# A change to a kernel

A Trainium2 kernel in Tile. Each change is traced through the code before it is run; then its result is given, and at the end why.

## The inputs

From the reference program:

~~~python
D_MODEL = 1024
BATCH = 1
SEQ = 256
DEPTH = 2
N_MIXERS = 2
N_CONV_LAYERS = (DEPTH + 1) // 2
N_ATTN_LAYERS = DEPTH // 2
D_FF = 2816
CONV_WIDTH = 31
N_HEADS = 16
HEAD_DIM = D_MODEL // N_HEADS
D_ATTN = N_HEADS * HEAD_DIM
BLOCK_Q = 128
RMS_EPS = 1e-6
LN_EPS = 1e-5
kernel_name = "macaron_conv_stickbreaking_hybrid"
_first_inputs = setup_inputs
_narrow_inputs = setup_inputs
_drawn_inputs = setup_inputs
def setup_inputs(seed: int = 0) -> dict:
    key = jax.random.key(seed)
    ks = jax.random.split(key, 16)
    f32 = jnp.float32
    nrm = lambda k, shape, scale: jax.random.normal(k, shape, f32) * scale
    return {
        "x": jax.random.normal(ks[0], (BATCH, SEQ, D_MODEL), f32),
        "norm_g": 1.0 + nrm(ks[1], (DEPTH, 3, D_MODEL), 0.01),
        "final_g": 1.0 + nrm(ks[2], (D_MODEL,), 0.01),
        "ffn_w_in": nrm(ks[3], (DEPTH, 2, D_MODEL, 2 * D_FF), D_MODEL ** -0.5),
        "ffn_w_out": nrm(ks[4], (DEPTH, 2, D_FF, D_MODEL), D_FF ** -0.5),
        "conv_w_pw1": nrm(ks[5], (N_CONV_LAYERS, D_MODEL, 2 * D_MODEL), D_MODEL ** -0.5),
        "conv_b_pw1": nrm(ks[6], (N_CONV_LAYERS, 2 * D_MODEL), 0.01),
        "conv_w_dw": nrm(ks[7], (N_CONV_LAYERS, CONV_WIDTH, D_MODEL), CONV_WIDTH ** -0.5),
        "conv_b_dw": nrm(ks[8], (N_CONV_LAYERS, D_MODEL), 0.01),
        "conv_ln_g": 1.0 + nrm(ks[9], (N_CONV_LAYERS, D_MODEL), 0.01),
        "conv_ln_b": nrm(ks[10], (N_CONV_LAYERS, D_MODEL), 0.01),
        "conv_w_pw2": nrm(ks[11], (N_CONV_LAYERS, D_MODEL, D_MODEL), D_MODEL ** -0.5),
        "conv_b_pw2": nrm(ks[12], (N_CONV_LAYERS, D_MODEL), 0.01),
        "attn_w_qkv": nrm(ks[13], (N_ATTN_LAYERS, D_MODEL, 3 * D_ATTN), D_MODEL ** -0.5),
        "attn_w_o": nrm(ks[14], (N_ATTN_LAYERS, D_ATTN, D_MODEL), D_ATTN ** -0.5),
    }
def setup_inputs(seed=0):
    import zlib
    import numpy as np
    out = dict(_first_inputs(seed))
    spreads = {}
    factors = {'norm_g': 4.982,
     'final_g': 31.096,
     'conv_b_pw1': 8.0,
     'conv_b_dw': 14.248,
     'conv_ln_g': 38.644,
     'conv_ln_b': 40.73,
     'conv_b_pw2': 28.108}
    for name, (base, spread) in spreads.items():
        noise = np.random.default_rng([zlib.crc32(name.encode()), seed]).standard_normal(out[name].shape)
        drawn = base * np.exp(spread * noise) if base else spread * noise
        out[name] = __import__('jax').numpy.asarray(drawn.astype(out[name].dtype))
    for name, factor in factors.items():
        out[name] = (out[name] * factor).astype(out[name].dtype)
    return out
def setup_inputs(seed=0):
    out = dict(_narrow_inputs(seed))
    wider = {'final_g': 6.31, 'conv_ln_g': 5.26, 'conv_ln_b': 5.12, 'conv_b_pw2': 5.22}
    for name, times in wider.items():
        mean = out[name].mean()
        out[name] = (mean + times * (out[name] - mean)).astype(out[name].dtype)
    return out
def setup_inputs(seed=0):
    import zlib
    import numpy as np
    out = dict(_drawn_inputs(seed))
    spreads = {}
    factors = {}
    for name, (base, spread) in spreads.items():
        noise = np.random.default_rng([zlib.crc32(name.encode()), seed]).standard_normal(out[name].shape)
        drawn = base * np.exp(spread * noise) if base else spread * noise
        out[name] = __import__('jax').numpy.asarray(drawn.astype(out[name].dtype))
    for name, factor in factors.items():
        out[name] = (out[name] * factor).astype(out[name].dtype)
    return out
~~~

## The kernel

This version passes the check below.

~~~python
from contextlib import ExitStack
import concourse.bass as bass
import concourse.tile as tile
from concourse import mybir
from concourse.masks import make_identity
from concourse._compat import with_exitstack
F32 = mybir.dt.float32
F32R = mybir.dt.float32r
BF16 = mybir.dt.bfloat16
AF = mybir.ActivationFunctionType
ALU = mybir.AluOpType
P = 128
D = 1024
KD = D // P
T = 2
DFF = 2816
NJ = DFF // 256
TAPS = 31
HEADS = 16
NPAIR = HEADS // 2
RMS_EPS = 1e-6
LN_EPS = 1e-5
NEG = -1.0e30
PAD = 224
@with_exitstack
def trunk_kernel(
    ctx: ExitStack,
    tc: tile.TileContext,
    x, norm_g, final_g, ffn_w_in, ffn_w_out,
    conv_w_pw1, conv_b_pw1, conv_w_dw, conv_b_dw, conv_ln_g, conv_ln_b,
    conv_w_pw2, conv_b_pw2, attn_w_qkv, attn_w_o,
    out,
):
    nc = tc.nc
    first_pool = ctx.enter_context(tc.tile_pool(name="first_pool", bufs=1))
    ring = ctx.enter_context(tc.tile_pool(name="ring", bufs=6))
    operands = ctx.enter_context(tc.tile_pool(name="operands", bufs=1))
    rawp = ctx.enter_context(tc.tile_pool(name="rawp", bufs=3))
    acts = ctx.enter_context(tc.tile_pool(name="acts", bufs=1))
    const = ctx.enter_context(tc.tile_pool(name="const", bufs=1))
    wk = ctx.enter_context(tc.tile_pool(name="wk", bufs=2))
    ps_u = ctx.enter_context(tc.tile_pool(name="ps_u", bufs=2, space=bass.MemoryType.PSUM))
    ps_t = ctx.enter_context(tc.tile_pool(name="ps_t", bufs=2, space=bass.MemoryType.PSUM))
    ps_v = ctx.enter_context(tc.tile_pool(name="ps_v", bufs=1, space=bass.MemoryType.PSUM))
    xt = [acts.tile([P, D], F32, name=f"x{t}") for t in range(T)]
    xv = x[0].rearrange("(t p) d -> t p d", p=P)
    ov = out[0].rearrange("(t p) d -> t p d", p=P)
    nc.gpsimd.memset(first_pool.tile([P, PAD], F32, name="pad"), 0.0)
    xT = operands.tile([P, T, KD, 2, P], F32R, name="xT")
    NG, NV = 48, 16 + 8
    grow = const.tile([NG, P], F32, name="grow")
    nc.scalar.dma_start(grow, norm_g.rearrange("i j (k p) -> (i j k) p", p=P))
    ident = const.tile([P, P], F32, name="ident")
    make_identity(nc, ident)
    vrow = const.tile([NV, P], F32, name="vrow")
    gvec = const.tile([P, NG], F32, name="gvec")
    vec = const.tile([P, NV], F32, name="vec")
    def load_rows_T(dst, src, n):
        ps = ps_t.tile([P, 512], F32, tag="tr", name="pst_vec")
        nc.tensor.transpose(ps[:, :n], src, ident[:n, :n])
        nc.vector.tensor_copy(dst, ps[:, :n])
    def load_vecs():
        r0 = 0
        for src in (
            conv_b_pw1.rearrange("i (k p) -> (i k) p", p=P),
            conv_b_dw.rearrange("i (k p) -> (i k) p", p=P),
        ):
            n = src.shape[0]
            load(vrow[r0 : r0 + n, :], src)
            r0 += n
        load_rows_T(vec, vrow, NV)
    B1, BD = 0, 16
    wd = const.tile([P, TAPS], F32, name="wd")
    wq = const.tile([P, 32, 8], F32, name="wq")
    ind = const.tile([P, 32], F32, name="ind")
    def load(dst, src):
        tc.keep_in_program_order(nc.sync.dma_start(dst, src))
    def load_conv_consts():
        load_vecs()
        nc.vector.tensor_reduce(
            ind, ident.rearrange("p (c i) -> p c i", i=4), axis=mybir.AxisListType.X, op=ALU.add
        )
        for dst, src in ((fg, conv_ln_g), (lnb, conv_ln_b)):
            load(dst, src[0:1, :].broadcast_to([P, D]))
        wrow = wk.tile([TAPS, P], F32, tag="sg", name="wrow")
        load(wrow, conv_w_dw[0, :, :P])
        ps = ps_t.tile([P, 512], F32, tag="tr", name="pst_wd")
        nc.tensor.transpose(ps[:, :TAPS], wrow, ident[:TAPS, :TAPS])
        nc.vector.tensor_copy(wd, ps[:, :TAPS])
        for b in range(2):
            rows = wk.tile([P, 4, 32], F32, tag="sg", name="rows")
            nc.gpsimd.memset(rows, 0.0)
            cols = slice(512 * b, 512 * b + 512)
            for m in range(8):
                i = 0 if m else 1
                load(
                    rows[16 * m : 16 * m + 16, i:, :],
                    conv_w_dw[0, 4 * m + i - 1 : 4 * m + 3, cols].rearrange("i (g c) -> g i c", c=32),
                )
            rowc = wk.tile([P, 32, 4], F32, tag="rowc", name="rowc")
            nc.gpsimd.tensor_copy(rowc, rows.rearrange("p i c -> p c i"))
            ps = ps_t.tile([P, 512], F32, tag="tr", name="pst_wq")
            nc.tensor.transpose(ps[:, :P], rowc.rearrange("p c i -> p (c i)"), ident)
            nc.vector.tensor_copy(
                wq[:, 16 * b : 16 * b + 16, :], ps[:, :P].rearrange("p (m g) -> p g m", g=16)
            )
    half = const.tile([P, 1], F32, name="half")
    nc.gpsimd.memset(half, -0.5)
    warm = const.tile([P, 1], F32, name="warm")
    nc.scalar.activation(warm, half, AF.Sigmoid)
    fg = const.tile([P, D], F32, name="fg")
    lnb = const.tile([P, D], F32, name="lnb")
    maskn = const.tile([P, P], BF16, name="maskn")
    identb = const.tile([P, P], BF16, name="identb")
    uid = [0]
    def nm(s):
        uid[0] += 1
        return f"{s}_{uid[0]}"
    def split(hi, lo, src, eng=None, copy=nc.scalar.copy):
        copy(hi, src)
        (eng or nc.vector).tensor_tensor(lo, src, hi.bitcast(F32), op=ALU.subtract)
    def load_w(src, shape, pieces=2):
        raw = rawp.tile([P, *shape], F32, tag="raw", name=nm("raw"))
        hi = ring.tile([P, *shape], F32R, tag="hi", name=nm("hi"))
        lo = ring.tile([P, *shape], F32R, tag="lo", name=nm("lo"))
        for c, s in enumerate(src):
            nc.sync.dma_start(raw[:, :, c, :], s)
        step = shape[0] // pieces
        for a in range(0, shape[0], step):
            ks = slice(a, a + step)
            split(hi[:, ks], lo[:, ks], raw[:, ks])
        return hi, lo
    def load_pairs(w, c0, c1, n, **kw):
        wv = w.rearrange("(k p) n -> p k n", p=P)
        return [
            load_w([wv[:, 4 * h : 4 * h + 4, c : c + n] for c in (c0, c1)], [4, 2, n], **kw) for h in range(2)
        ]
    def load_rows(w, k0, **kw):
        wv = w.rearrange("(k p) n -> p k n", p=P)
        hi, lo = load_w([wv[:, k0 : k0 + 2, :]], [2, 1, D], **kw)
        return hi[:, :, 0, :], lo[:, :, 0, :]
    def mm3(ps, lh, ll, rh, rl, start, stop):
        nc.tensor.matmul(ps, lh, rh, start=start, stop=False)
        nc.tensor.matmul(ps, lh, rl, start=False, stop=False)
        nc.tensor.matmul(ps, ll, rh, start=False, stop=stop)
    def rstd_of(ssum, scale, eps, name):
        v = wk.tile([P, 1], F32, tag="v1", bufs=4, name=nm("var"))
        nc.gpsimd.tensor_scalar(v, ssum, scale, eps, op0=ALU.mult, op1=ALU.add)
        r = wk.tile([P, 1], F32, tag=name, bufs=2, name=nm(name))
        nc.gpsimd.tensor_tensor(r, v, half, op=ALU.pow)
        return r
    def rms_stats(t):
        sq = wk.tile([P, D], F32, tag="sc4", name=nm("sq"))
        ss = wk.tile([P, 1], F32, tag="ss", bufs=4, name=nm("ss"))
        nc.scalar.activation(sq, xt[t], AF.Square, accum_out=ss)
        return rstd_of(ss, 1.0 / D, RMS_EPS, f"rstd{t}")
    def turn_x(t, q):
        ps = ps_t.tile([P, 4, P], F32, tag="tr", name=nm("ptr"))
        for i in range(4):
            k = 4 * q + i
            nc.tensor.transpose(ps[:, i, :], xt[t][:, k * P : (k + 1) * P], ident)
        return ps
    def gain(ps, gi, q):
        xg = wk.tile([P, 4, P], F32, tag="B", bufs=4, name=nm("xg"))
        g = gvec[:, gi * 8 + 4 * q : gi * 8 + 4 * q + 4]
        nc.vector.tensor_tensor(xg, ps, g.unsqueeze(2).broadcast_to([P, 4, P]), op=ALU.mult)
        return xg
    def operand(t):
        return xT[:, t, :, 0, :], xT[:, t, :, 1, :]
    def split_x(t, q, xg):
        h, l = operand(t)
        split(h[:, 4 * q : 4 * q + 4, :], l[:, 4 * q : 4 * q + 4, :], xg)
    def boundary(t, gi):
        for q in range(2):
            split_x(t, q, gain(turn_x(t, q), gi, q))
        return *operand(t), rms_stats(t)
    def u_step(ps, t, k, units):
        h, l = operand(t)
        wh, wl = units[k // 4]
        mm3(ps, h[:, k, :], l[:, k, :], wh[:, k % 4], wl[:, k % 4], k == 0, k == KD - 1)
    def u_mm(t, units, between=None, at=2):
        ps = ps_u.tile([P, 512], F32, tag="u", name=nm("psu"))
        for k in range(KD):
            u_step(ps, t, k, units)
            if between is not None and k == at:
                between()
        return ps
    def u_cm(units):
        wts = [(h[:, k, :], l[:, k, :]) for h, l in units for k in range(h.shape[1])]
        ps = ps_u.tile([P, T, 2, P], F32, tag="u", name=nm("psc"))
        for k, (h, l) in enumerate(wts):
            last = k == KD - 1
            if not last:
                nc.tensor.matmul(ps, h, xT[:, :, k, :, :], start=k == 0, stop=False)
            nc.tensor.matmul(ps[:, :, 0, :], l, xT[:, :, k, 0, :], start=False, stop=False)
            if last:
                nc.tensor.matmul(ps, h, xT[:, :, k, :, :], start=False, stop=True)
        u = wk.tile([P, T, P], F32, tag="A", bufs=10, name=nm("u"))
        nc.scalar.copy(u, ps[:, :, 1, :])
        nc.vector.tensor_tensor(u, ps[:, :, 0, :], u, op=ALU.add)
        return u
    def row_rstd(hTs):
        pr = ps_t.tile([P, T, P], F32, tag="tr", name=nm("pr"))
        for t in range(T):
            rb = wk.tile([P, P], F32, tag="A", bufs=10, name=nm("rb"))
            nc.gpsimd.tensor_copy(rb, hTs[t][2].broadcast_to([P, P]))
            nc.tensor.transpose(pr[:, t, :], rb, ident)
        rrow = acts.tile([P, T, P], F32, tag="rrow", name=nm("rrow"))
        nc.vector.tensor_copy(rrow, pr)
        return rrow
    def ffn(i, f, gi, hTs, next_gi, first=None, start=None, hook=None, final=False):
        w_in, w_out = ffn_w_in[i, f], ffn_w_out[i, f]
        act, aT = {}, {}
        def gate(t, j, ps):
            rstd = hTs[t][2]
            s = wk.tile([P, 256], F32, tag="A", bufs=10, name=nm("s"))
            nc.scalar.activation(s, ps[:, 0:256], AF.Sigmoid, scale=rstd)
            p = wk.tile([P, 256], F32, tag="A", bufs=10, name=nm("p"))
            nc.vector.scalar_tensor_tensor(p, ps[:, 0:256], rstd, s, op0=ALU.mult, op1=ALU.mult)
            a = wk.tile([P, 256], F32, tag="A", bufs=10, name=nm("a"))
            nc.vector.scalar_tensor_tensor(a, ps[:, 256:512], rstd, p, op0=ALU.mult, op1=ALU.mult)
            act[t, j] = a
        def A(t, j):
            a = act.pop((t, j))
            pt = ps_t.tile([P, 2, P], F32, tag="tr", name=nm("ptr"))
            for q in range(2):
                nc.tensor.transpose(pt[:, q, :], a[:, q * P : (q + 1) * P], ident)
            ah = operands.tile([P, 2, P], F32R, tag="H", bufs=4, name=nm("ah"))
            al = operands.tile([P, 2, P], F32R, tag="L", bufs=4, name=nm("al"))
            split(ah, al, pt)
            aT[t, j] = [ah[:, q, :] for q in range(2)], [al[:, q, :] for q in range(2)]
        def C(j, units, rrow):
            hs, ls = [], []
            for q in range(2):
                for c in range(2):
                    u = u_cm([w[:, :, c, q * P : (q + 1) * P] for w in unit] for unit in units)
                    if c == 0:
                        nc.vector.tensor_tensor(u, u, rrow, op=ALU.mult)
                        a = wk.tile([P, T, P], F32, tag="A", bufs=10, name=nm("s"))
                        nc.scalar.activation(a, u, AF.Sigmoid)
                        nc.vector.tensor_tensor(a, a, u, op=ALU.mult)
                        nc.gpsimd.tensor_tensor(a, a, rrow, op=ALU.mult)
                    else:
                        nc.vector.tensor_tensor(a, a, u, op=ALU.mult)
                ah = operands.tile([P, T, P], F32R, tag="H", bufs=4, name=nm("ah"))
                al = operands.tile([P, T, P], F32R, tag="L", bufs=4, name=nm("al"))
                split(ah, al, a)
                hs.append(ah)
                ls.append(al)
            for t in range(T):
                aT[t, j] = [h[:, t, :] for h in hs], [l[:, t, :] for l in ls]
        def V(t, j, unit, qs=(0, 1)):
            ah, al = aT[t, j]
            wh, wl = unit
            order = [(0, 0), (0, 1), (1, 0), (1, 1)]
            if j == NJ - 1:
                order = [(0, 0), (1, 0), (0, 1), (1, 1)]
            for q, n in order:
                if q not in qs:
                    continue
                ns = slice(n * 512, (n + 1) * 512)
                mm3(
                    pv[t][n], ah[q], al[q], wh[:, q, ns], wl[:, q, ns],
                    j == 0 and q == 0, j == NJ - 1 and q == 1,
                )
        def end(t):
            for n in range(2):
                ns = slice(n * 512, (n + 1) * 512)
                nc.vector.scalar_tensor_tensor(
                    xt[t][:, ns], pv[t][n], 0.5, xt[t][:, ns], op0=ALU.mult, op1=ALU.add
                )
            if final:
                sq = wk.tile([P, D], F32, tag="sc4", name=nm("sq"))
                ss = [wk.tile([P, 1], F32, tag="ss", bufs=4, name=nm("ss")) for _ in range(2)]
                for n in range(2):
                    ns = slice(n * 512, (n + 1) * 512)
                    nc.scalar.activation(sq[:, ns], xt[t][:, ns], AF.Square, accum_out=ss[n])
                    nc.vector.tensor_tensor(xt[t][:, ns], xt[t][:, ns], fg[:, ns], op=ALU.mult)
                s0 = wk.tile([P, 1], F32, tag="v1", bufs=4, name=nm("s0"))
                nc.gpsimd.tensor_scalar(s0, ss[0], 1.0 / D, RMS_EPS, op0=ALU.mult, op1=ALU.add)
                v = wk.tile([P, 1], F32, tag="v1", bufs=4, name=nm("var"))
                nc.gpsimd.tensor_scalar(v, ss[1], 1.0 / D, s0, op0=ALU.mult, op1=ALU.add)
                rstd = wk.tile([P, 1], F32, tag="rstd0", name=nm("rstd"))
                nc.gpsimd.tensor_tensor(rstd, v, half, op=ALU.pow)
                o = wk.tile([P, D], F32, tag="sc4", name=nm("o"))
                nc.vector.tensor_scalar(o[:, :512], xt[t][:, :512], rstd, None, op0=ALU.mult)
                nc.sync.dma_start(ov[t][:, :512], o[:, :512])
                nc.scalar.activation(o[:, 512:], xt[t][:, 512:], AF.Copy, scale=rstd)
                nc.scalar.dma_start(ov[t][:, 512:], o[:, 512:])
                return None
            return boundary(t, next_gi)
        lead = start(gate) if start else 1
        pv = [
            [ps_v.tile([P, 512], F32, tag=f"v{t}{n}", name=nm("psv")) for n in range(2)]
            for t in range(T)
        ]
        outs, vus = [None, None], []
        for j in range(NJ):
            if j == 0 and first:
                units = first
            elif not start or j >= lead:
                units = load_pairs(w_in, 256 * j, DFF + 256 * j, 256, pieces=2 if j else 4)
            if j == 0 or j >= lead:
                vus += [load_rows(w_out, 2 * c) for c in range(len(vus), j + 1)]
            if j == lead:
                rrow = row_rstd(hTs)
            if j < lead:
                if not start:
                    for t in range(T):
                        gate(t, j, u_mm(t, units))
                for t in range(T):
                    A(t, j)
            else:
                C(j, units, rrow)
            if j == NJ - 1:
                V(0, j - 1, vus[j - 1])
                V(1, j - 1, vus[j - 1], (0,))
                V(0, j, vus[j])
                outs[0] = end(0)
                V(1, j - 1, vus[j - 1], (1,))
                V(1, j, vus[j])
                outs[1] = end(1)
            elif j:
                for t in range(T):
                    V(t, j - 1, vus[j - 1])
            if j == 5 and hook:
                hook()
        return outs
    def conv(hTs, next_gi, next_w):
        H = TAPS
        SW = H - 3 + T * P
        acc = [
            operands.tile([P, T * P], F32, tag="HL"[k // 4], bufs=4, name=nm("acc")) for k in range(KD)
        ]
        up, sks, wbs, vunits = [], {}, [], []
        units = {}
        def fetch(srcs, shape):
            raw = rawp.tile([P, *shape], F32, tag="raw", name=nm("raw"))
            for c, src in enumerate(srcs):
                nc.sync.dma_start(raw[:, :, c, :], src)
            return [raw, shape]
        def cast(unit):
            raw, shape = unit
            hi = ring.tile([P, *shape], F32R, tag="hi", name=nm("hi"))
            lo = ring.tile([P, *shape], F32R, tag="lo", name=nm("lo"))
            for k in range(shape[0]):
                split(hi[:, k], lo[:, k], raw[:, k])
            unit[:] = hi, lo
        def fetch_chunk(w, c0, c1, h):
            wv = w.rearrange("(k p) n -> p k n", p=P)
            return fetch([wv[:, 4 * h : 4 * h + 4, c : c + 2 * P] for c in (c0, c1)], [4, 2, 2 * P])
        def fetch_in(e, h):
            units.setdefault(e, []).append(fetch_chunk(conv_w_pw1[0], 2 * e * P, D + 2 * e * P, h))
        def fetch_out(c):
            wv = conv_w_pw2[0].rearrange("(k p) n -> p k n", p=P)
            vunits.append(fetch([wv[:, 2 * c : 2 * c + 2, :]], [2, 1, D]))
        pending = []
        def finish():
            if pending:
                pending.pop()()
        def U(e, t, *todo, at=2):
            def between():
                finish()
                for f, *args in todo:
                    f(*args)
            ps = u_mm(t, units[e], between=between, at=at)
            vg = wk.tile([P, 4, P], F32, tag="B", bufs=4, name=nm("vg"))
            nc.scalar.activation(vg, ps, AF.Copy, scale=hTs[t][2])
            def gate():
                pt = ps_t.tile([P, 4, P], F32, tag="tr", name=nm("ptr"))
                for q in range(4):
                    nc.tensor.transpose(pt[:, q, :], vg[:, q, :], ident)
                for q, k in enumerate((2 * e, 2 * e + 1)):
                    s = wk.tile([P, P], F32, tag="sg", name=nm("sg"))
                    nc.scalar.activation(s, pt[:, 2 + q, :], AF.Sigmoid, bias=vec[:, B1 + 8 + k : B1 + 9 + k])
                    nc.vector.scalar_tensor_tensor(
                        up[k][:, H + t * P : H + (t + 1) * P],
                        pt[:, q, :], vec[:, B1 + k : B1 + k + 1], s, op0=ALU.add, op1=ALU.mult,
                    )
                    if e == 3:
                        shifted(k, *((0, SW - P), (SW - P, SW))[t])
                    elif t == T - 1 and k:
                        shifted(k, 0, SW)
            pending.append(gate)
        def weights(e):
            wb = ring.tile([P, 2, 32, 32], F32, tag=("hi", "lo")[e % 2], name=nm("wb"))
            for i in range(2) if e else (1,):
                k = 2 * e + i
                nc.vector.tensor_tensor(
                    wb[:, i],
                    ind.unsqueeze(1).broadcast_to([P, 32, 32]),
                    wq[:, 4 * k : 4 * k + 4, :].rearrange("p g m -> p (g m)").unsqueeze(2)
                    .broadcast_to([P, 32, 32]),
                    op=ALU.mult,
                )
            wbs.append(wb)
        def shifted(k, a, b):
            if k not in sks:
                sks[k] = wk.tile([P, 4, SW], F32, tag="sk", bufs=5, name=nm("sk"))
            for g in range(4):
                v = up[k][32 * g : 32 * g + 32, a:b]
                (nc.scalar if k == 7 else nc.sync).dma_start(
                    sks[k][:, g, a:b], bass.AP(tensor=v.tensor, offset=v.offset, ap=[v.ap[0], [1, 4], [1, b - a]])
                )
        def taps(k, tb, nt, pool, tag):
            wb, sk = wbs[k // 2][:, k % 2], sks[k]
            pc = pool.tile([P, nt * P], F32, tag=tag, name=nm("pc"))
            for m in range(8):
                for g in range(4):
                    c = 4 * m + tb * P
                    nc.tensor.matmul(
                        pc[32 * g : 32 * g + 32, :], wb[:, 8 * g + m, :], sk[:, g, c : c + nt * P],
                        start=m == 0, stop=m == 7,
                    )
                if m == 3:
                    finish()
            nc.scalar.activation(
                acc[k][:, tb * P : (tb + nt) * P], pc, AF.Identity, bias=vec[:, BD + k : BD + k + 1]
            )
        def taps_dve(a, b):
            for tau in range(a, b):
                src, w = up[0][:, tau + 1 : tau + 1 + T * P], wd[:, tau : tau + 1]
                if tau == 0:
                    nc.vector.tensor_scalar(acc[0], src, w, vec[:, BD : BD + 1], op0=ALU.mult, op1=ALU.add)
                else:
                    nc.vector.scalar_tensor_tensor(acc[0], src, w, acc[0], op0=ALU.mult, op1=ALU.add)
        stats, pls, ms = {}, {}, {}
        def norm_in(t, q):
            if t not in stats:
                stats[t] = wk.tile([P, 2, 6], F32, tag="st", name=nm("st"))
            pl = ps_v.tile([P, 4, P], F32, tag=f"v{t}{q}", name=nm("pl"))
            for i in range(4):
                nc.tensor.transpose(pl[:, i, :], acc[4 * q + i][:, t * P : (t + 1) * P], ident)
            nc.vector.bn_stats(stats[t][:, q, :], pl.rearrange("p k c -> p (k c)"))
            pls[t, q] = pl
        def norm(t):
            st = stats[t]
            mv = wk.tile([P, 2], F32, tag="mv", name=nm("mv"))
            nc.vector.bn_aggr(mv, st.rearrange("p a b -> p (a b)"))
            rstd = rstd_of(mv[:, 1:2], 1.0, LN_EPS, "lnr")
            ms[t] = []
            for q in range(2):
                qs = slice(512 * q, 512 * q + 512)
                pl = pls[t, q].rearrange("p k c -> p (k c)")
                z = wk.tile([P, 512], F32, tag="B", bufs=4, name=nm("z"))
                m = wk.tile([P, 512], F32, tag="B", bufs=4, name=nm("m"))
                nc.vector.scalar_tensor_tensor(
                    z, pl, mv[:, 0:1], fg[:, qs], op0=ALU.subtract, op1=ALU.mult
                )
                nc.vector.scalar_tensor_tensor(z, z, rstd, lnb[:, qs], op0=ALU.mult, op1=ALU.add)
                nc.scalar.activation(m, z, AF.Sigmoid)
                nc.vector.tensor_tensor(m, z, m, op=ALU.mult)
                ms[t].append(m)
        def turn(t, q):
            pt = ps_t.tile([P, 4, P], F32, tag="tr", name=nm("ptr"))
            for i in range(4):
                nc.tensor.transpose(pt[:, i, :], ms[t][q][:, i * P : (i + 1) * P], ident)
            ks = slice(4 * q, 4 * q + 4)
            split(xT[:, t, ks, 0, :], xT[:, t, ks, 1, :], pt)
        def out_mm(t, n, *todo):
            ns = slice(n * 512, (n + 1) * 512)
            pv = ps_v.tile([P, 512], F32, tag=f"v{t}{n}", name=nm("psv"))
            for k in range(KD):
                wh, wl = vunits[k // 2]
                mm3(
                    pv, xT[:, t, k, 0, :], xT[:, t, k, 1, :], wh[:, k % 2, 0, ns], wl[:, k % 2, 0, ns],
                    k == 0, k == KD - 1,
                )
                if k == 0:
                    for f, *args in todo:
                        f(*args)
            nc.vector.tensor_tensor(xt[t][:, ns], pv, xt[t][:, ns], op=ALU.add)
        for _ in range(KD):
            up.append(wk.tile([P, H + T * P], F32, tag="A", bufs=10, name=nm("up")))
            nc.gpsimd.memset(up[-1][:, :H], 0.0)
        outs, nxt = [], []
        E = mybir.EngineType
        with tc.manual_schedule(engines={E.PE, E.SP, E.Activation, E.DVE}):
            fetch_in(0, 0)
            fetch_in(0, 1)
            fetch_in(1, 0)
            for unit in units[0]:
                cast(unit)
            fetch_in(1, 1)
            fetch_in(2, 0)
            U(0, 0, (cast, units[1][0]))
            fetch_in(2, 1)
            U(0, 1, (cast, units[1][1]))
            fetch_in(3, 0)
            U(1, 0, (weights, 0), (cast, units[2][0]), (taps_dve, 0, 5))
            fetch_in(3, 1)
            b2 = wk.tile([P, D], F32, tag="sc4", name="b2")
            nc.sync.dma_start(b2, conv_b_pw2[0:1, :].broadcast_to([P, D]))
            U(1, 1, (cast, units[2][1]), (taps_dve, 5, 10))
            fetch_out(0)
            U(2, 0, (weights, 1), (cast, units[3][0]), (taps_dve, 10, 13))
            fetch_out(1)
            taps(1, 0, T, ps_v, "v11")
            taps_dve(13, 19)
            U(2, 1, (cast, units[3][1]), (taps_dve, 19, 22))
            fetch_out(2)
            taps_dve(22, 28)
            U(3, 0, (weights, 2), (cast, vunits[0]), (cast, vunits[1]))
            fetch_out(3)
            nxt.append(fetch_chunk(next_w, 0, DFF, 0))
            taps(2, 0, T, ps_v, "v01")
            taps_dve(28, TAPS)
            taps(3, 0, T, ps_v, "v11")
            weights(3)
            taps(4, 0, 1, ps_v, "v01")
            cast(vunits[2])
            taps(5, 0, 1, ps_v, "v11")
            for t in range(T):
                nc.vector.tensor_tensor(xt[t], xt[t], b2, op=ALU.add)
            taps(6, 0, 1, ps_v, "v01")
            taps(7, 0, 1, ps_v, "v11")
            U(3, 1, (norm_in, 0, 0), (norm_in, 0, 1), (norm, 0), (cast, vunits[3]), at=0)
            nxt.append(fetch_chunk(next_w, 0, DFF, 1))
            taps(4, 1, 1, ps_u, "u")
            turn(0, 0)
            taps(5, 1, 1, ps_u, "u")
            turn(0, 1)
            cast(nxt[0])
            out_mm(0, 0)
            taps(6, 1, 1, ps_u, "u")
            norm_in(1, 0)
            taps(7, 1, 1, ps_u, "u")
            out_mm(0, 1, (norm_in, 1, 1), (norm, 1))
            for q in range(2):
                turn(1, q)
            cast(nxt[1])
            out_mm(1, 0)
            outs.append(boundary(0, next_gi))
            out_mm(1, 1)
        outs.append(boundary(1, next_gi))
        return outs, nxt
    def attention(hTs, next_gi):
        scale = 1.0 / 8.0
        wv = attn_w_qkv[0].rearrange("(k p) (c n) -> p k c n", p=P, c=3)
        nc.gpsimd.memset(maskn, 0.0)
        nc.gpsimd.affine_select(
            out=maskn, in_=maskn, compare_op=ALU.is_gt, fill=NEG, base=0, pattern=[[-1, P]], channel_multiplier=1
        )
        make_identity(nc, identb)
        W0, W1 = P + 1, 2 * P + 1
        WS = W0 + W1
        ones = wk.tile([P, WS], F32, tag="sk", bufs=5, name="ones")
        nc.gpsimd.memset(ones, 0.0)
        nc.gpsimd.memset(ones[:, P : P + 1], 1.0)
        nc.gpsimd.memset(ones[:, WS - 1 : WS], 1.0)
        nbs = []
        for i in range(2):
            nb = wk.tile([P, WS], F32, tag="sk", bufs=5, name=f"nb{i}")
            nc.gpsimd.memset(nb, 0.0)
            nbs.append(nb)
        vs, qks, atts, aTs, oTs, vus, outs = {}, {}, {}, {}, {}, {}, []
        def load_v(g, pieces=2):
            return [
                load_w([wv[:, 4 * h : 4 * h + 4, 2, g * 512 : g * 512 + 512]], [4, 1, 512], pieces=pieces)
                for h in range(2)
            ]
        def project_v(g, t, units):
            ps = u_mm(t, units)
            if t == 0:
                vs[g] = wk.tile([P, T, 512], F32, tag="sc4", name=nm("vs"))
            nc.scalar.activation(vs[g][:, t, :], ps, AF.Copy, scale=hTs[t][2])
        def load_qk(p):
            return load_w([wv[:, :, c, p * P : (p + 1) * P] for c in range(2)], [KD, 2, P])
        def project_qk(p, c, unit):
            u = u_cm([[w[:, :, c, :] for w in unit]])
            if c == 0:
                qks[p] = wk.tile([P, 2, T, P], F32, tag="B", bufs=4, name=nm("qk"))
            nc.gpsimd.tensor_tensor(qks[p][:, c], u, rrow, op=ALU.mult)
        def scores(p):
            qk = qks.pop(p)
            halves = [slice(64 * e, 64 * e + 64) for e in range(2)]
            pzs = [ps_v.tile([P, 3, P], F32, tag=f"v1{e}", name=nm("pz")) for e in range(2)]
            for q, ks in ((0, slice(0, 1)), (1, slice(0, 2))):
                for pz, es in zip(pzs, halves):
                    nc.tensor.matmul(
                        pz[:, q : 2 * q + 1, :], qk[es, 0, q, :], qk[es, 1, ks, :], start=True, stop=False
                    )
                for pz in pzs:
                    nc.tensor.matmul(pz[:, 2 * q, :], identb, maskn, start=False, stop=True)
            for e in range(2):
                pz, nb = pzs[e], nbs[e]
                be = wk.tile([P, 3, P], F32, tag="B", bufs=4, name=nm("be"))
                nc.scalar.activation(nb[:, 0:P], pz[:, 0, :], AF.Sigmoid, scale=-scale)
                nc.scalar.activation(
                    nb[:, W0 : W0 + 2 * P], pz[:, 1:3, :].rearrange("p a b -> p (a b)"), AF.Sigmoid, scale=-scale
                )
                nc.scalar.activation(be, pz, AF.Sigmoid, scale=scale)
                sc = wk.tile([P, WS], F32, tag="A", bufs=10, name=nm("scan"))
                nc.vector.tensor_tensor_scan(
                    sc[:, ::-1], nb[:, ::-1], ones[:, ::-1], 1.0, op0=ALU.mult, op1=ALU.add
                )
                a = wk.tile([P, 3, P], F32, tag="A", bufs=10, name=nm("aa"))
                nc.vector.tensor_tensor(a[:, 0, :], be[:, 0, :], sc[:, 1 : P + 1], op=ALU.mult)
                nc.vector.tensor_tensor(
                    a[:, 1:3, :].rearrange("p a b -> p (a b)"), be[:, 1:3, :].rearrange("p a b -> p (a b)"),
                    sc[:, W0 + 1 :], op=ALU.mult,
                )
                atts[p, e] = a
        def transpose_a(p):
            for e in range(2):
                a = atts.pop((p, e))
                pa = ps_t.tile([P, 3, P], F32, tag="tr", name=nm("pa"))
                for c in range(3):
                    nc.tensor.transpose(pa[:, c, :], a[:, c, :], ident)
                aT = wk.tile([P, 3, P], F32, tag="A", bufs=10, name=nm("aT"))
                nc.vector.tensor_copy(aT, pa)
                aTs[p, e] = aT
        def weigh(p):
            po = ps_v.tile([P, T, P], F32, tag="v00", name=nm("po"))
            v0, v1 = (vs[p // 4][:, t, p % 4 * P : (p % 4 + 1) * P] for t in range(T))
            at = [aTs.pop((p, e)) for e in range(2)]
            halves = [slice(64 * e, 64 * e + 64) for e in range(2)]
            for aT, es in zip(at, halves):
                nc.tensor.matmul(po[es, :, :], v0[:, es], aT[:, 0:2, :], start=True, stop=False)
            for aT, es in zip(at, halves):
                nc.tensor.matmul(po[es, 1, :], v1[:, es], aT[:, 2, :], start=False, stop=True)
            oh = operands.tile([P, T, P], F32R, tag="H", bufs=4, name=nm("oh"))
            ol = operands.tile([P, T, P], F32R, tag="L", bufs=4, name=nm("ol"))
            split(oh, ol, po)
            oTs[p] = (oh, ol)
        def wo(g, t, ns=(0, 1)):
            if g not in vus:
                vus[g] = load_rows(attn_w_o[0], 2 * g)
            wh, wl = vus[g]
            for n in ns:
                cs = slice(n * 512, (n + 1) * 512)
                ps = ps_u.tile([P, 512], F32, tag="u", name=nm("pwo"))
                for q in range(2):
                    oh, ol = oTs[2 * g + q]
                    mm3(ps, oh[:, t, :], ol[:, t, :], wh[:, q, cs], wl[:, q, cs], q == 0, q == 1)
                nc.vector.tensor_tensor(xt[t][:, cs], ps, xt[t][:, cs], op=ALU.add)
        vu = load_v(0, 4)
        project_v(0, 0, vu)
        rrow = row_rstd(hTs)
        for i in range(NPAIR):
            unit = load_qk(i)
            project_qk(i, 0, unit)
            if i == 1:
                project_v(0, 1, vu)
            project_qk(i, 1, unit)
            if i >= 2:
                transpose_a(i - 2)
            if i >= 1:
                scores(i - 1)
            if i == 3:
                vu = load_v(1)
            if i in (3, 4):
                project_v(1, i - 3, vu)
            if i >= 2:
                weigh(i - 2)
            if i == 5:
                wo(0, 0)
                wo(0, 1)
        last = NPAIR - 1
        transpose_a(last - 1)
        scores(last)
        wo(1, 0)
        wo(1, 1)
        weigh(last - 1)
        wo(2, 0)
        transpose_a(last)
        wo(2, 1, (0,))
        weigh(last)
        wo(2, 1, (1,))
        for t in range(T):
            wo(3, t)
            outs.append(boundary(t, next_gi))
        return outs
    hTs = []
    def start(gate):
        wv = ffn_w_in[0, 0].rearrange("(k p) (c n) -> p k c n", p=P, c=2)
        spare = ps_v.tile([P, P], F32, tag="v11", name="spare")
        units = [[], []]
        def keep_busy(n):
            for _ in range(n):
                nc.tensor.transpose(spare, ident, ident)
        def fetch(j):
            for h in range(2):
                raw = rawp.tile([P, 4, 2, 256], F32, tag="raw", name=nm("raw"))
                for k in range(4):
                    nc.sync.dma_start(raw[:, k], wv[:, 4 * h + k, :, 256 * j : 256 * j + 256])
                units[j].append([raw])
        def cast(j, k, eng=None):
            unit = units[j][k // 4]
            if k % 4 == 0:
                unit += [
                    ring.tile([P, 4, 2, 256], F32R, tag=tag, name=nm(tag)) for tag in ("hi", "lo")
                ]
            raw, hi, lo = unit
            split(hi[:, k % 4], lo[:, k % 4], raw[:, k % 4], eng)
        def mm(j, *steps):
            for t, k in steps:
                u_step(ps[j][t], t, k, [unit[1:] for unit in units[j]])
        E = mybir.EngineType
        with tc.manual_schedule(engines={E.PE, E.SP, E.Activation, E.DVE}):
            for n in range(2):
                nc.sync.dma_start(xt[0][:, n * 512 : n * 512 + 512], xv[0][:, n * 512 : n * 512 + 512])
            nc.sync.dma_start(xt[1], xv[1])
            fetch(0)
            fetch(1)
            ps = [[ps_u.tile([P, 512], F32, tag="u", name=nm("psu")) for _ in range(T)]]
            ps.append([ps_v.tile([P, 512], F32, tag=f"v{t}0", name=nm("psu")) for t in range(T)])
            keep_busy(9)
            load_rows_T(gvec, grow, NG)
            pts = [turn_x(0, q) for q in range(2)]
            xgs = [gain(pts[q], 0, q) for q in range(2)]
            for q in range(2):
                split_x(0, q, xgs[q])
            keep_busy(8)
            pts = [turn_x(1, q) for q in range(2)]
            cast(0, 0)
            xgs = [gain(pts[0], 0, 0)]
            cast(0, 1, nc.gpsimd)
            xgs.append(gain(pts[1], 0, 1))
            split_x(1, 0, xgs[0])
            mm(0, (0, 0))
            cast(0, 2)
            split_x(1, 1, xgs[1])
            mm(0, (0, 1))
            cast(0, 3, nc.gpsimd)
            mm(0, (0, 2), (1, 0))
            rstds = [rms_stats(0)]
            cast(0, 4)
            mm(0, (1, 1), (1, 2), (0, 3))
            cast(0, 5)
            rstds.append(rms_stats(1))
            hTs.extend((*operand(t), rstds[t]) for t in range(T))
            mm(0, (1, 3), (0, 4))
            cast(0, 6)
            mm(0, (1, 4), (0, 5))
            cast(0, 7)
            mm(0, (1, 5), (0, 6))
            cast(1, 0)
            mm(0, (0, 7))
            gate(0, 0, ps[0][0])
            mm(0, (1, 6), (1, 7))
            cast(1, 1)
            gate(1, 0, ps[0][1])
            for k in range(6):
                mm(1, (0, k), (1, k))
                cast(1, k + 2)
            mm(1, (0, 6), (0, 7))
            gate(0, 1, ps[1][0])
            mm(1, (1, 6), (1, 7))
            gate(1, 1, ps[1][1])
        return 2
    hTs = ffn(0, 0, 0, hTs, 1, start=start, hook=load_conv_consts)
    hTs, first = conv(hTs, 2, ffn_w_in[0, 1])
    hTs = ffn(0, 1, 2, hTs, 3, first=first)
    hTs = ffn(1, 0, 3, hTs, 4)
    hTs = attention(hTs, 5)
    nc.sync.dma_start(fg, final_g.rearrange("(o d) -> o d", o=1).broadcast_to([P, D]))
    ffn(1, 1, 5, hTs, None, final=True)
_INS = [
    "x", "norm_g", "final_g", "ffn_w_in", "ffn_w_out", "conv_w_pw1", "conv_b_pw1", "conv_w_dw", "conv_b_dw",
    "conv_ln_g", "conv_ln_b", "conv_w_pw2", "conv_b_pw2", "attn_w_qkv", "attn_w_o",
]
def kernel(**inputs):
    import numpy as np
    import concourse.bacc as bacc
    from concourse.bass_utils import run_bass_kernel_spmd
    nc = bacc.Bacc("TRN2", target_bir_lowering=False, num_devices=1, dynamic_dma_scratch_size=1024)
    arrays, args = {}, []
    for name in _INS:
        a = np.ascontiguousarray(inputs[name])
        arrays[f"in_{name}_dram"] = a
        args.append(
            nc.dram_tensor(f"in_{name}_dram", a.shape, mybir.dt.from_np(a.dtype), kind="ExternalInput").ap()
        )
    o = nc.dram_tensor("out_dram", (1, T * P, D), F32, kind="ExternalOutput").ap()
    with tile.TileContext(nc) as tc:
        trunk_kernel(tc, *args, o)
    r = run_bass_kernel_spmd(nc, [arrays], core_ids=[0])
    return r.results[0]["out_dram"]
~~~

## The check

Each version is built for the chip and then run in the instruction-level simulator with its race detector on. The run must end, and the outputs must be finite and agree with the reference within bounds. A version can fail by a data race, a semaphore race, a deadlock, NaN or inf, wrong values, a read of memory that it has not written, or a refusal by the build. The simulator fills memory that was never written with NaN and refuses most reads of bytes that still belong to an earlier tile. Tile gives a tile its slot at its first write; tiles of one tag take their slots in the order in which the code first writes them, while other ready work may be reordered; a deadlock over slots is found when the kernel is built.

## Change 1, to the kernel above

~~~diff
--- before.py
+++ after.py
@@ -70,7 +70,6 @@
             r0 += n
         load_rows_T(vec, vrow, NV)
     B1, BD = 0, 16
-    wd = const.tile([P, TAPS], F32, name="wd")
     wq = const.tile([P, 32, 8], F32, name="wq")
     ind = const.tile([P, 32], F32, name="ind")
     def load(dst, src):
@@ -82,11 +81,6 @@
         )
         for dst, src in ((fg, conv_ln_g), (lnb, conv_ln_b)):
             load(dst, src[0:1, :].broadcast_to([P, D]))
-        wrow = wk.tile([TAPS, P], F32, tag="sg", name="wrow")
-        load(wrow, conv_w_dw[0, :, :P])
-        ps = ps_t.tile([P, 512], F32, tag="tr", name="pst_wd")
-        nc.tensor.transpose(ps[:, :TAPS], wrow, ident[:TAPS, :TAPS])
-        nc.vector.tensor_copy(wd, ps[:, :TAPS])
         for b in range(2):
             rows = wk.tile([P, 4, 32], F32, tag="sg", name="rows")
             nc.gpsimd.memset(rows, 0.0)
@@ -379,12 +373,12 @@
                     )
                     if e == 3:
                         shifted(k, *((0, SW - P), (SW - P, SW))[t])
-                    elif t == T - 1 and k:
+                    elif t == T - 1:
                         shifted(k, 0, SW)
             pending.append(gate)
         def weights(e):
             wb = ring.tile([P, 2, 32, 32], F32, tag=("hi", "lo")[e % 2], name=nm("wb"))
-            for i in range(2) if e else (1,):
+            for i in range(2):
                 k = 2 * e + i
                 nc.vector.tensor_tensor(
                     wb[:, i],
@@ -417,13 +411,6 @@
             nc.scalar.activation(
                 acc[k][:, tb * P : (tb + nt) * P], pc, AF.Identity, bias=vec[:, BD + k : BD + k + 1]
             )
-        def taps_dve(a, b):
-            for tau in range(a, b):
-                src, w = up[0][:, tau + 1 : tau + 1 + T * P], wd[:, tau : tau + 1]
-                if tau == 0:
-                    nc.vector.tensor_scalar(acc[0], src, w, vec[:, BD : BD + 1], op0=ALU.mult, op1=ALU.add)
-                else:
-                    nc.vector.scalar_tensor_tensor(acc[0], src, w, acc[0], op0=ALU.mult, op1=ALU.add)
         stats, pls, ms = {}, {}, {}
         def norm_in(t, q):
             if t not in stats:
@@ -487,39 +474,39 @@
             fetch_in(2, 1)
             U(0, 1, (cast, units[1][1]))
             fetch_in(3, 0)
-            U(1, 0, (weights, 0), (cast, units[2][0]), (taps_dve, 0, 5))
+            U(1, 0, (weights, 0), (cast, units[2][0]))
             fetch_in(3, 1)
             b2 = wk.tile([P, D], F32, tag="sc4", name="b2")
             nc.sync.dma_start(b2, conv_b_pw2[0:1, :].broadcast_to([P, D]))
-            U(1, 1, (cast, units[2][1]), (taps_dve, 5, 10))
+            U(1, 1, (cast, units[2][1]))
             fetch_out(0)
-            U(2, 0, (weights, 1), (cast, units[3][0]), (taps_dve, 10, 13))
+            taps(0, 0, T, ps_v, "v01")
+            U(2, 0, (weights, 1), (cast, units[3][0]))
             fetch_out(1)
             taps(1, 0, T, ps_v, "v11")
-            taps_dve(13, 19)
-            U(2, 1, (cast, units[3][1]), (taps_dve, 19, 22))
+            U(2, 1, (cast, units[3][1]))
             fetch_out(2)
-            taps_dve(22, 28)
-            U(3, 0, (weights, 2), (cast, vunits[0]), (cast, vunits[1]))
+            U(3, 0, (cast, vunits[0]), (weights, 2))
             fetch_out(3)
             nxt.append(fetch_chunk(next_w, 0, DFF, 0))
             taps(2, 0, T, ps_v, "v01")
-            taps_dve(28, TAPS)
+            weights(3)
             taps(3, 0, T, ps_v, "v11")
-            weights(3)
+            cast(vunits[1])
             taps(4, 0, 1, ps_v, "v01")
+            taps(5, 0, 1, ps_v, "v11")
             cast(vunits[2])
-            taps(5, 0, 1, ps_v, "v11")
+            taps(6, 0, 1, ps_v, "v01")
             for t in range(T):
                 nc.vector.tensor_tensor(xt[t], xt[t], b2, op=ALU.add)
-            taps(6, 0, 1, ps_v, "v01")
             taps(7, 0, 1, ps_v, "v11")
-            U(3, 1, (norm_in, 0, 0), (norm_in, 0, 1), (norm, 0), (cast, vunits[3]), at=0)
+            U(3, 1, (norm_in, 0, 0), (norm_in, 0, 1), (norm, 0), at=0)
             nxt.append(fetch_chunk(next_w, 0, DFF, 1))
             taps(4, 1, 1, ps_u, "u")
             turn(0, 0)
             taps(5, 1, 1, ps_u, "u")
             turn(0, 1)
+            cast(vunits[3])
             cast(nxt[0])
             out_mm(0, 0)
             taps(6, 1, 1, ps_u, "u")
~~~

### Trace

1. Inventory in diff order.
- `wd` is deleted, with its `wrow` load (tag `sg`), transpose (tag `tr`) and copy.
- The gate now calls `shifted(k, 0, SW)` for k=0 too, so tag `sk` (bufs=5) gets 8 tiles instead of 7.
- `weights(0)` fills both halves of `wb`.
- `taps_dve` and its calls are deleted.
- `taps(0, 0, T, ps_v, "v01")` is added after `fetch_out(0)`.
- `U(3, 0)` now casts only `vunits[0]`, then runs `weights(2)`. `weights(3)` moves before `taps(3)`.
- `cast(vunits[1])` moves after `taps(3)`, `cast(vunits[2])` after `taps(5,0)`, `cast(vunits[3])` after `turn(0, 1)`. The `b2` additions move after `taps(6,0)`.

2. Deleted names. `wd` was read only in `taps_dve`, and both are gone. The removed `sg` and `tr` tiles only lighten those tags.

3. Who writes the data for k=0? `wq[:, 16*b : 16*b+16, :]` for b=0,1 covers all 32 groups, so `wq[:, 0:4]` is written. `weights(0)` with i=0 writes `wb[:, 0]`. `up[0]` gets columns 0..30 by memset, 31..158 in gate (0,0) and 159..286 in gate (0,1). `SW` = 31-3+256 = 284, and the four-shift read ends at 283+3 = 286. All bytes exist.

4. Is the value the same? `sk` partition 4c+i at column 4m+n holds `up[4m+i+n]`. Its weight is tap 4m+i-1, with a zero row for tap -1. The deleted code read `up[tau+1+n]`, so 4m+i = tau+1 agrees. For m=7 the slice ends at 28+256 = 284, inside the tile. The bias `vec[:, BD + k]` at k=0 is the former one.

5. PSUM for `taps(0)`: `pc` is 256 fp32 = 1 KiB, within a bank. The four column groups g write different 32-partition quadrants. The Trainium skill's PSUM page says `first_mm` clears the bank only on the quadrants written, so the interleaved groups are independent. Tag `v01` runs taps 0, 2, 4, 6 and then `norm_in(0,1)`; each earlier tile is evacuated by an earlier `acc` activation.

6. When do the pending gates run? Gate (0,1) runs in `U(1,0)` and writes sk0, sk1. Gate (1,1) now runs in `taps(0)` at m=3 and writes sk2, sk3. Gate (2,0) runs in `taps(1)`. Gate (2,1) runs in `U(3,0)` and writes sk4, sk5. Gate (3,0) runs in `taps(2)` at m=3 and writes the first parts of sk6, sk7. Gate (3,1) runs in `taps(4,1)`. Each `taps(k)` follows its `shifted(k)`.

7. Do the five `sk` slots suffice? sk0..sk4 fill them. sk5 takes sk0's slot after `taps(0)`, and sk6 takes sk1's after `taps(1)`. sk7 takes sk2's after `taps(2)`, whose m=4..7 matmuls follow on PE without needing the Activation queue. This handover alone does not block.

8. Ring tag `hi`, six slots: u00,u01,u10,u11,W0,u20; then u21,u30 take u0's slots, and u31 uses a released one. In `U(3,0)` v0 and W2 enter with u30,u31 live. Adding v1 and v2 gives exactly six live. v3 comes after `U(3,1)`, when u30 and u31 are free. Tag `lo`: before v1, W1 ends at `taps(3)`; u30,u31,v0,W3,v1,v2 make six, and v3 follows u3's release. n0 then makes six with W3, which ends at `taps(7,1)` before n1. The ring closes.

9. Raw tag, `bufs=3`. Fetch order is in00,in01,in10,in11,in20,in21,in30,in31,out0,out1,out2,out3,nxt0,nxt1. Each fetch needs the cast three places before it. in31 needs cast u20 in `U(1,0)`; out2 needs u31 in `U(2,1)`; out3 needs v0 in `U(3,0)`. Those are all earlier in the code. nxt0 needs v1's cast, because out1, out2 and out3 occupy the three slots. Formerly that cast stood in `U(3, 0)`, before the nxt0 fetch. Now `cast(vunits[1])` stands after `taps(3)`, later than `nxt.append(fetch_chunk(next_w, 0, DFF, 0))`.

10. Can SP afford that wait? The block is `manual_schedule` over PE, SP, Activation and DVE, so each keeps program order. SP after out3 is: nxt0, then `shifted(6, 0, SW-P)` from gate (3,0). Activation from that gate is: two sigmoids, the `shifted(7)` DMA (`nc.scalar if k == 7`), the acc2 activation, the acc3 activation, then the v1 copy. On hardware dependencies alone, v1 needs PE taps 2 and 3, whose sk2, sk3 and W1 are already written. It does not read sk6.

11. Does slot order add an edge? In gate (3,0), k=6 precedes k=7. Tiles of one tag are first written in code order, so sk7's first write on Activation follows sk6's first write on SP. The chain is:
- sk7 first write (Activation) waits for sk6 first write (SP);
- sk6 stands behind nxt0 on SP;
- nxt0 waits for a raw slot, released only when cast v1 has read out1;
- cast v1's `hi` copy is on Activation, behind the sk7 DMA.

That is a closed cycle.

12. Can another link be cut? The casts of out2 and out3 come later still on Activation, so no other raw slot opens. `split` uses `copy=nc.scalar.copy`, and `cast` in `conv` passes no other engine. One `sk` slot is free then (sk2..sk5 live), so sk7 could pass only if taken ahead of sk6, which the code order of first writes excludes. Before the change v1's cast preceded nxt0, so the chain was open.

13. Remaining moves. nxt1 needs v2's cast, which precedes `U(3,1)`. v3's cast precedes every `out_mm`; `out_mm(0,0)` is its first reader. The `b2` additions precede every `out_mm`. `weights(3)` before `taps(3)` only fills a free `lo` slot. None adds a fault.

14. Weighing. Values, bytes and PSUM all hold. The one fault is the slot cycle among raw (nxt0), `sk` (sk6, sk7) and the moved v1 cast. It is a scheduling cycle, independent of data, so the build should find it before any simulation. The doubt is whether slot handing keeps sk6 before sk7 across two queues. The forecast is a deadlock.

Verdict before the run: it deadlocks (chance of passing: 24 in 100).

### Result

The version deadlocked.

~~~text
DeadlockException: Deadlock detected!
Tile raw_383_2426 (needed by I-2427, InstDMACopy from kernel.py::334) is waiting for a slot of tag 'raw' of pool 'rawp' (bufs=3); all of that tag's slots are held by raw_362_2281, raw_371_2365, raw_382_2424.
Tile pc_394_2527 (needed by I-2528, InstMatmult from kernel.py::405) is waiting for a slot of tag 'v01' of pool 'ps_v' (bufs=1); all of that tag's slots are held by pc_384_2429.
If the tiles on a line above must be live at the same time, raise bufs= for their tag or give some of them another tag.
  line 763, in kernel: with tile.TileContext(nc) as tc:
~~~

## Trying a fix

Step 11 found the cycle. `raw_383` is nxt0's tile; `raw_362`, `raw_371` and `raw_382` hold out1, out2 and out3. `pc_384` is `taps(2)`'s tile, stuck behind sk7's DMA, so `pc_394` of `taps(4)` waits. The nxt0 fetch must follow the moved v1 cast.

~~~diff
--- before.py
+++ after.py
@@ -489,9 +489,9 @@
             U(3, 0, (cast, vunits[0]), (weights, 2))
             fetch_out(3)
-            nxt.append(fetch_chunk(next_w, 0, DFF, 0))
             taps(2, 0, T, ps_v, "v01")
             weights(3)
             taps(3, 0, T, ps_v, "v11")
             cast(vunits[1])
+            nxt.append(fetch_chunk(next_w, 0, DFF, 0))
             taps(4, 0, 1, ps_v, "v01")
             taps(5, 0, 1, ps_v, "v11")
~~~

SP now issues sk6's first DMAs right after out3, so sk7, the `taps(2)` evacuation and the v1 cast can follow on Activation. That cast frees out1's slot for nxt0. nxt1 still follows the v2 cast. Both ring tags peak at six live tiles, which leaves no spare slot; a hidden fault there or in the new `taps(0)` is the remaining risk, and a small one. Chance of passing: 88 in 100.

The patched version passed the check.

The pass confirms that issuing the nxt0 fetch after `cast(vunits[1])` removes the deadlock; it does not isolate the `sk` link, and the patched version was not run on a chip. The patch cures the fault and keeps every part of the change. The fetch needs out1's slot, so it could not have started before the v1 cast had read that slot in any case. Casting v1 ahead of the fetch in its old place should open the cycle too, but it was not run and takes back that move.

## Why change 1 failed

A fetch into a full tag waits for the cast that empties a slot, and that cast must not depend on anything behind the fetch on its queue. `manual_schedule` supplies the first half, since it keeps each engine's program order; Tile's first writes of one tag in code order likely supply the link from SP to Activation. Before the change, `(cast, vunits[1])` inside `U(3, 0)` stood ahead of the fetch and protected it.

On a chip. The build stops while the instructions are being ordered, so no program exists and nothing reaches a chip.

The trace in hindsight. Steps 9 to 12 decided it and hold: the fourth `raw` fetch ahead of the v1 cast, closed through sk6 and sk7. The message confirms the full `raw` tag, and its `v01` line agrees with Activation stopping before acc2. The `sk` link rests on the code-order rule, not on the message. The pass of the patched version bears out steps 8 and 13 as well: once the cycle is open, the ring tags and the other moves block nothing.

To carry over. When a cast that releases a slot is moved later under `manual_schedule`, count the fetches of that tag issued before it and still uncast against `bufs`, and follow what stands behind the blocked fetch on its queue.
